# A change to a kernel

A Trainium2 kernel in Tile. Each change is traced through the code before it is run; then its result is given, and at the end why.

## The inputs

From the reference program:

~~~python
D_MODEL = 1024
BATCH = 1
SEQ = 2048
DEPTH = 1
D_MIX = D_MODEL
HEAD_DIM = 64
A_WIDTH = D_MIX // 4
A_BLOCKS = A_WIDTH // HEAD_DIM
A_BLOCK = HEAD_DIM
CONV_W = 4
LRU_C = 8.0
B_WIDTH = 3 * D_MIX // 8
B_HEADS = B_WIDTH // HEAD_DIM
B_DK = HEAD_DIM
B_DV = HEAD_DIM
B_FDIM = B_HEADS * B_DK
CHUNK = 64
C_WIDTH = D_MIX - A_WIDTH - B_WIDTH
C_HEADS = C_WIDTH // HEAD_DIM
C_HEAD = HEAD_DIM
C_LORA_W = 64
C_LORA_A = 64
C_LORA_G = 128
C_COLS = 3 * C_WIDTH + C_LORA_W + C_LORA_A + C_LORA_G
P_SIZES = (A_WIDTH, A_WIDTH, B_FDIM, B_FDIM, B_WIDTH, B_WIDTH, C_COLS)
P_WIDTH = 2 * A_WIDTH + 2 * B_FDIM + 2 * B_WIDTH + C_COLS
D_FF = -(-8 * D_MODEL // (3 * 256)) * 256
NORM_EPS = 1e-6
GN_EPS = 64e-5
kernel_name = 'hybrid_rglru_hgrn2_rwkv7_block'
_first_inputs = setup_inputs
_narrow_inputs = setup_inputs
~~~

The reference program's inputs, by name, type and shape:

~~~text
x: float32 [1, 2048, 1024]
c: float32 [1, 1024]
norm1_g: float32 [1, 1024]
norm2_g: float32 [1, 1024]
ada_w: float32 [1, 1024, 6144]
ada_b: float32 [1, 6144]
w_in: float32 [1, 1024, 3456]
conv_w: float32 [1, 4, 256]
conv_b: float32 [1, 256]
rg_w: float32 [1, 4, 64, 64]
rg_b: float32 [1, 256]
ig_w: float32 [1, 4, 64, 64]
ig_b: float32 [1, 256]
lru_lam: float32 [1, 256]
hgrn_lb: float32 [1, 384]
rwkv_mu: float32 [1, 1408]
rwkv_w0: float32 [1, 384]
rwkv_w_up: float32 [1, 64, 384]
rwkv_a0: float32 [1, 384]
rwkv_a_up: float32 [1, 64, 384]
rwkv_g_up: float32 [1, 128, 384]
rwkv_k_k: float32 [1, 384]
rwkv_k_a: float32 [1, 384]
rwkv_r_k: float32 [1, 6, 64]
rwkv_lnx_w: float32 [1, 384]
rwkv_lnx_b: float32 [1, 384]
mix_beta: float32 [1, 1024]
w_out: float32 [1, 1024, 1024]
ffn_w_gate: float32 [1, 1024, 2816]
ffn_w_up: float32 [1, 1024, 2816]
ffn_w_down: float32 [1, 2816, 1024]
final_g: float32 [1024]
~~~

## The kernel

This version passes the check below.

~~~python
from contextlib import contextmanager
from itertools import chain, islice, zip_longest
import numpy as np
import concourse.bass as bass
import concourse.tile as tile
from concourse import mybir
from concourse._compat import with_exitstack
F = mybir.dt.float32
R = mybir.dt.float32r
I8 = mybir.dt.int8
AF = mybir.ActivationFunctionType
OP = mybir.AluOpType
PSUM = bass.MemoryType.PSUM
T = 2048
D = 1024
FF = 2816
TB = 512
KC = D // 128
NB = T // TB
NF = FF // 128
NIN = 27
NCH = TB // 64
NG = TB // 128
EPS = 1e-6
GN_EPS = 64e-5
DEC = 0.6065306597126334
PCOLS = {}
IN_ORDER = (25, 26, 19, 16, 22, 7, 4, 10, 13, 0, 2, 20, 17, 23, 8, 5, 11, 14, 1, 3, 21, 18, 24, 9, 6, 12, 15)
def _param_cols():
    n = 0
    for name, k in (("c", 8), ("n1", 8), ("n2", 8), ("ada_b", 48), ("conv_w", 8), ("conv_b", 2), ("rg_b", 2),
                    ("ig_b", 2), ("lam", 2), ("lb", 3), ("mu", 11), ("w0", 3), ("a0", 3), ("k_k", 3), ("k_a", 3),
                    ("r_k", 3), ("lnx_w", 3), ("lnx_b", 3), ("beta", 8), ("final_g", 8)):
        PCOLS[name] = (n, n + k)
        n += k
    return n
NPAR = _param_cols()
@with_exitstack
def hybrid_kernel(ctx, tc, x, par, ada_w, w_in, rgw, igw, w_up, a_up, g_up, w_out,
                  w_gate, w_upf, w_down, cst, msk, out):
    nc = tc.nc
    V, A, G, PE, SP = nc.vector, nc.scalar, nc.gpsimd, nc.tensor, nc.sync
    cp = ctx.enter_context(tc.tile_pool(name="cp", bufs=1))
    dp = ctx.enter_context(tc.tile_pool(name="dp", bufs=1))
    mp = ctx.enter_context(tc.tile_pool(name="mp", bufs=1))
    pp = ctx.enter_context(tc.tile_pool(name="pp", bufs=1, space=PSUM))
    clock = {"load": 0, "feed": 1000000, "mix": 2000000, "dense": 3000000}
    levels = ["feed"]
    tc.cur_priority = clock["feed"]
    @contextmanager
    def level(name):
        clock[levels[-1]] = tc.cur_priority
        levels.append(name)
        tc.cur_priority = clock[name]
        yield
        clock[name] = tc.cur_priority
        levels.pop()
        tc.cur_priority = clock[levels[-1]]
    def act(o, i, f=AF.Copy, **k):
        return A.activation(o, i, f, **k)
    def stt(o, a, s, b, op0, op1):
        return V.scalar_tensor_tensor(o, a, s, b, op0=op0, op1=op1)
    def ts(o, a, s1, s2, op0, op1):
        return V.tensor_scalar(o, a, s1, s2, op0=op0, op1=op1)
    NBUF = {"tr": 10, "th": 8}
    def tile_of(tag, dt=F):
        return mp.tile([128, 520], dt, name=tag, bufs=NBUF[tag])
    def tr_():
        return tile_of("tr")[:, 0:TB]
    def tr65_():
        return tile_of("tr").rearrange("p (c t) -> p c t", t=65)
    def th_():
        return tile_of("th")[:, 0:TB]
    def bank(tag, bufs):
        return pp.tile([128, 512], F, name=tag, bufs=bufs)
    def pm_():
        return bank("pm", 2)
    def ph_():
        return bank("ph", 1)
    def xs_():
        return dp.tile([128, TB], F, name="xs", bufs=13)
    def parts_():
        return dp.tile([128, TB], R, name="hh", bufs=16), dp.tile([128, TB], R, name="hl", bufs=16)
    P = cp.tile([128, NPAR], F, name="P")
    SP.dma_start(P, par)
    def pc(name, i=0):
        a, b = PCOLS[name]
        assert a + i < b
        return P[:, a + i:a + i + 1]
    def pcs(name):
        a, b = PCOLS[name]
        return P[:, a:b]
    def raw_w(src):
        w = dp.tile([128, TB], F, name="wr", bufs=3)
        SP.dma_start(w[:, :src.shape[1]], src)
        return w
    cs = cp.tile([128, 8], F, name="cs")
    act(cs, pcs("c"), AF.Sigmoid)
    V.tensor_mul(cs, cs, pcs("c"))
    ab = PCOLS["ada_b"][0]
    Q = cp.tile([128, 80], F, name="Q")
    A1, B1 = Q[:, 64:72], Q[:, 72:80]
    aones = cp.tile([128, 128], R, name="aones")
    V.memset(aones.bitcast(F), 1.0)
    ones = cp.tile([128, 128], F, name="ones")
    V.memset(ones, 1.0)
    epsc = cp.tile([128, 3], F, name="epsc")
    V.memset(epsc[:, 0:1], EPS)
    V.memset(epsc[:, 1:2], GN_EPS)
    V.memset(epsc[:, 2:3], 1e-12)
    eps_n, eps_g, eps_k = epsc[:, 0:1], epsc[:, 1:2], epsc[:, 2:3]
    Q2 = cp.tile([128, 32], F, name="Q2")
    A2, B2, G1, G2 = Q2[:, 0:8], Q2[:, 8:16], Q2[:, 16:24], Q2[:, 24:32]
    ADA = {0: B1, 1: A1, 2: G1, 3: B2, 4: A2, 5: G2}
    def ada_tile(w, part, half, k):
        c = part * D + half * 512
        SP.dma_start(w, ada_w[k * 128:(k + 1) * 128, c:c + 512])
    def ada(part, half, tile, bank_, acc_, pe=()):
        h = slice(half * 4, half * 4 + 4)
        dst, o = ADA[part][:, h], ab + part * 8
        acc, p = None, None
        def product(w, x):
            for j in range(4):
                PE.matmul(p[:, j:j + 1], w[:, j * 128:(j + 1) * 128], x, start=(first and j == 0), stop=False,
                          skip_group_check=True)
        for k in range(KC):
            with level("feed"):
                w = tile()
                ada_tile(w, part, half, k)
                if k in pe:
                    first = p is None
                    p = p if p is not None else bank_()
                    product(w, cs[:, k:k + 1])
                elif acc is not None:
                    stt(acc, w, cs[:, k:k + 1], acc, OP.mult, OP.add)
                else:
                    acc = acc_()
                    ts(acc, w, cs[:, k:k + 1], None, OP.mult, OP.bypass)
            yield
        with level("feed"):
            first = p is None
            p = p if p is not None else bank_()
            product(acc, ones[:, 0:1])
            V.tensor_add(dst, p[:, 0:4], P[:, o:o + 8][:, h])
            if part in (1, 4):
                stt(dst, dst, 1.0, pcs("n1" if part == 1 else "n2")[:, h], OP.add, OP.mult)
    def ada_rest():
        for part in range(2, 6):
            for half in range(2):
                yield from ada(part, half, lambda: dp.tile([128, TB], F, name="wr", bufs=3), lambda: bank("pd", 3), xs_)
    def split(src, hi, lo):
        act(hi, src)
        G.tensor_sub(lo, src, hi.bitcast(F))
    def split_v(src, hi, lo):
        i = act(hi, src)
        V.tensor_sub(lo, src, hi.bitcast(F))
        return i
    def w_parts():
        return dp.tile([128, TB], R, name="wh", bufs=4), dp.tile([128, TB], R, name="wl", bufs=4)
    def load_w(src, fn):
        ws = []
        with level("load"):
            for c in range(0, src.shape[1], TB):
                n = min(TB, src.shape[1] - c)
                w = raw_w(src[:, c:c + n])
                hi, lo = w_parts()
                fn(w[:, :n], hi[:, :n], lo[:, :n])
                ws.append((hi, lo))
        return ws
    def project(h, *cols):
        ps = [bank("pd", 3) for ws in cols]
        tot = 3 * len(h)
        with level("dense"):
            for k, (hh, hl) in enumerate(h):
                c = slice((k % 4) * 128, (k % 4 + 1) * 128)
                for p, ws in zip(ps, cols):
                    wh, wl = ws[k // 4]
                    for n, (a, b) in enumerate(((wh, hh), (wh, hl), (wl, hh)), 3 * k):
                        PE.matmul(p, a[:, c], b, start=(n == 0), stop=(n == tot - 1))
        return ps
    def blocksum(src, p, tag):
        n = src.shape[1]
        hi = tile_of(tag, R)[:, 0:n]
        lo = tile_of(tag, R)[:, 0:n]
        p = p[:, 0:n]
        split_v(src, hi, lo)
        PE.matmul(p, bones, hi, start=True, stop=False)
        return p, PE.matmul(p, bones, lo, start=False, stop=True)
    def order(i, j):
        tc.add_manual_dep(i.ins, j.ins.name,
                          mybir.DependencyInfo(mybir.DependencyClass.NoSync, mybir.DependencyReason.DATA),
                          reason="order of issue")
    def rsqrt_of(r, p, scale, eps, table=None):
        p, mm = p
        if table is None:
            table = A.preload_act_table_set("natural_log")
            order(table, mm)
        order(act(r, p, AF.Ln, scale=scale, bias=eps), table)
        act(r, r, AF.Exp, scale=-0.5)
        return r
    def square_sum(s, t, k):
        s, last = s or (None, None)
        if last is not None:
            if s is None:
                s = last
            else:
                V.tensor_add(s, s, last)
        q = xs_()
        if k == KC - 1:
            V.tensor_mul(q, t, t)
        else:
            act(q, t, AF.Square)
        return s, q
    def rstd_of(s):
        s, last = s
        hi, lo = w_parts()
        table = A.preload_act_table_set("natural_log")
        order(table, split_v(s, hi, lo))
        p = bank("pd", 3)
        PE.matmul(p, aones, hi, start=True, stop=False)
        PE.matmul(p, aones, lo, start=False, stop=False)
        PE.matmul(p, ones, last, start=False, stop=True)
        r = dp.tile([128, TB], F, name="rstd", bufs=2)
        return rsqrt_of(r, (p, None), 1.0 / D, eps_n, table)
    def load_x(src, b, k):
        t = xs_()
        SP.dma_start(t, src[k, :, b * TB:(b + 1) * TB])
        return t
    def x_stats(bs, step):
        for b in bs:
            s = None
            for k in range(KC):
                with level("feed"):
                    s = square_sum(s, load_x(x, b, k), k)
                if k % step == step - 1:
                    yield
            with level("feed"):
                RS[b] = rstd_of(s)
    def make_h(xt, rs, gain, shift, table=None, ks=range(KC)):
        hs = []
        def low(k, t, hi, lo):
            stt(lo, t, shift[:, k:k + 1], hi.bitcast(F), OP.add, OP.subtract)
            hs.append((hi, lo))
        todo = []
        for k in ks:
            t = xs_()
            stt(t, xt(k), gain[:, k:k + 1], rs, OP.mult, OP.mult)
            hi, lo = parts_()
            i = act(hi, t, AF.Identity, bias=shift[:, k:k + 1])
            todo.append((k, t, hi, lo))
            if len(todo) > 2:
                low(*todo.pop(0))
        for a in todo:
            low(*a)
        if table is not None:
            order(A.preload_act_table_set(table), i)
        return hs
    def drain(it):
        for _ in it:
            pass
    RS = {}
    with level("feed"):
        xt, xsum = [], None
        first = zip_longest(*(ada(part, 0, tile, ph_, th_) for part, tile in ((1, tr_), (0, th_))))
        for k in range(KC):
            xt.append(load_x(x, 0, k))
            xsum = square_sum(xsum, xt[k], k)
            next(first)
        rs = rstd_of(xsum)
        drain(first)
        head = IN_ORDER[:2]
        W = {c: load_w(w_in[c], split_v) for c in head}
        h0 = make_h(lambda k: xt[k], rs, A1, B1, ks=range(4))
        drain(zip_longest(*(ada(part, 1, tile, ph_, th_, (0, 1)) for part, tile in ((1, tr_), (0, th_)))))
        h0 += make_h(lambda k: xt[k], rs, A1, B1, ks=range(4, KC))
    def norm1(b):
        with level("feed"):
            return make_h(lambda k: load_x(x, b, k), RS.pop(b), A1, B1)
    with level("mix"):
        C = mp.tile([128, 256 + 520], F, name="C")
        SP.dma_start(C, cst[:, 128:])
        ident = C[:, 0:128]
        gmask = C[:, 128:256]
        d0 = C[:, 256:776]
        M = mp.tile([128, 3, TB // 2], I8, name="M")
        for l in range(3):
            w = th_()[:, 0:TB // 2]
            SP.dma_start(w, msk[:, l * TB // 2:(l + 1) * TB // 2])
            V.tensor_copy(M[:, l, :], w)
        bones = cp.tile([128, 128], R, name="bones")
        w = th_()
        SP.dma_start(w[:, 0:128], cst[:, 0:128])
        V.tensor_copy(bones, w[:, 0:128])
        omu, nkk, oka, lb, olb = Q[:, 0:11], Q[:, 11:14], Q[:, 14:17], Q[:, 17:20], Q[:, 20:23]
        sp, nsp8, sp8 = Q[:, 24:26], Q[:, 26:28], Q[:, 28:30]
        s1, s2, s3 = Q[:, 32:35], Q[:, 35:38], Q[:, 38:41]
        ts(omu, pcs("mu"), -1.0, 1.0, OP.mult, OP.add)
        ts(nkk, pcs("k_k"), -1.0, None, OP.mult, OP.bypass)
        ts(oka, pcs("k_a"), -1.0, 1.0, OP.mult, OP.add)
        V.tensor_sub(s1, pcs("lb"), pcs("lb"))
        act(s1, s1, AF.Exp)
        V.reciprocal(s2, s1)
        V.tensor_mul(s1, s1, s2)
        V.tensor_sub(lb, s1, s1)
        ts(olb, lb, -1.0, 1.0, OP.mult, OP.add)
        act(s1[:, 0:2], pcs("lam"), AF.Abs)
        act(s1[:, 0:2], s1[:, 0:2], AF.Exp, scale=-1.0)
        ts(s2[:, 0:2], s1[:, 0:2], 1.0, None, OP.add, OP.bypass)
        act(s3[:, 0:2], s2[:, 0:2], AF.Ln)
        ts(s2[:, 0:2], s2[:, 0:2], -1.0, None, OP.add, OP.bypass)
        ts(sp, s2[:, 0:2], 0.0, None, OP.is_equal, OP.bypass)
        V.tensor_add(s2[:, 0:2], s2[:, 0:2], sp)
        V.tensor_add(s3[:, 0:2], s3[:, 0:2], sp)
        V.reciprocal(s2[:, 0:2], s2[:, 0:2])
        V.tensor_mul(s3[:, 0:2], s3[:, 0:2], s2[:, 0:2])
        V.tensor_mul(s3[:, 0:2], s3[:, 0:2], s1[:, 0:2])
        ts(s2[:, 0:2], pcs("lam"), -1.0, 0.0, OP.mult, OP.max)
        V.tensor_add(sp, s2[:, 0:2], s3[:, 0:2])
        ts(nsp8, sp, -8.0, None, OP.mult, OP.bypass)
        ts(sp8, sp, 8.0, None, OP.mult, OP.bypass)
        wau = mp.tile([128, 384], F, name="wau")
        SP.dma_start(wau[0:64], w_up)
        SP.dma_start(wau[64:128], a_up)
        gup = mp.tile([128, 384], F, name="gup")
        SP.dma_start(gup, g_up)
        rgt = mp.tile([128, 2, 128], F, name="rgt")
        igt = mp.tile([128, 2, 128], F, name="igt")
        for j in range(2):
            SP.dma_start(rgt[:, j, :], rgw[j])
            SP.dma_start(igt[:, j, :], igw[j])
    pcar = cp.tile([128, 11], F, name="pcar")
    V.memset(pcar, 0.0)
    Hc = cp.tile([128, 3, 64], F, name="Hc")
    V.memset(Hc, 0.0)
    pd = tc.dram_tile([NIN, 128, T], F, name="pd")
    yd = tc.dram_tile([KC, 128, T], F, name="yd")
    def load_p(t, c, b):
        A.dma_start(t, pd[c, :, b * TB:(b + 1) * TB])
        return t
    def shifted(b, i, t):
        p = tile_of("tr")
        V.tensor_copy(p[:, 7:8], pcar[:, i:i + 1])
        load_p(p[:, 8:520], 16 + i, b)
        V.tensor_copy(pcar[:, i:i + 1], p[:, 519:520])
        act(t, p[:, 8:520], AF.Copy, scale=omu[:, i:i + 1])
        stt(t, p[:, 7:519], pc("mu", i), t, OP.mult, OP.add)
        return t
    def lora(b):
        t1 = mp.tile([128, TB], F, name="l1", bufs=1)
        shifted(b, 9, t1)
        act(t1[0:64], t1[0:64], AF.Tanh)
        t2 = mp.tile([128, TB], F, name="l2", bufs=1)
        shifted(b, 10, t2)
        act(t2, t2, AF.Sigmoid)
        return t1, t2
    HD = ((slice(0, 64), slice(64, 128)), (slice(64, 128), slice(0, 64)))
    def c64(t):
        return t.rearrange("p (c t) -> p c t", t=64)
    def rwkv(b, pr, lr):
        cols = slice(pr * 128, (pr + 1) * 128)
        l1, l2 = lr
        k = shifted(b, 3 + pr, tr_())
        pz = pm_()
        PE.matmul(pz, wau[0:64, cols], l1[0:64], start=True, stop=True)
        sc = tr65_()
        V.memset(sc[:, :, 0:1], 0.0)
        act(sc[:, :, 1:65], c64(pz), AF.Sigmoid, bias=pc("w0", pr))
        pz = pm_()
        PE.matmul(pz, wau[64:128, cols], l1[64:128], start=True, stop=True)
        a = tr_()
        act(a, pz, AF.Sigmoid, bias=pc("a0", pr))
        cum = tr65_()
        V.tensor_tensor_scan(cum.rearrange("p c t -> p (c t)"), d0, sc.rearrange("p c t -> p (c t)"), 0.0,
                             op0=OP.mult, op1=OP.add)
        E = tr65_()
        act(E, cum, AF.Exp, scale=-DEC)
        Ei = tr_()
        act(c64(Ei), cum[:, :, 1:65], AF.Exp, scale=DEC)
        sq = tr_()
        act(sq, k, AF.Square, scale=pc("k_k", pr))
        rn = rsqrt_of(sq, blocksum(sq, pm_(), "tr"), 1.0, eps_k)
        kap = tr_()
        stt(kap, k, nkk[:, pr:pr + 1], rn, OP.mult, OP.mult)
        KG = mp.tile([128, 2, NCH, 128], F, name="KG", bufs=1)
        BK = mp.tile([128, NCH, 128], F, name="BK", bufs=1)
        GB = mp.tile([128, NCH, 128], F, name="GB", bufs=1)
        VS = mp.tile([128, 2, NCH, 64], F, name="VS", bufs=1)
        for e in range(2):
            s, o = HD[e]
            V.tensor_mul(KG[s, e, :, 0:64], c64(kap)[s], E[s, :, 0:64])
        stt(kap, kap, -1.0, a, OP.mult, OP.mult)
        for e in range(2):
            s, o = HD[e]
            V.tensor_mul(BK[s, :, e * 64:e * 64 + 64], c64(kap)[s], c64(Ei)[s])
        ts(a, a, pc("k_a", pr), oka[:, pr:pr + 1], OP.mult, OP.add)
        V.tensor_mul(k, k, a)
        for e in range(2):
            s, o = HD[e]
            V.tensor_mul(BK[s, :, 64 - e * 64:128 - e * 64], c64(k)[s], c64(Ei)[s])
        r = shifted(b, pr, tr_())
        for e in range(2):
            s, o = HD[e]
            V.tensor_mul(KG[s, e, :, 64:128], c64(r)[s], E[s, :, 1:65])
        we = mp.tile([128, NCH], F, name="we", bufs=2)
        V.tensor_copy(we, E[:, :, 64])
        stt(r, r, pc("r_k", pr), k, OP.mult, OP.mult)
        v = shifted(b, 6 + pr, tr_())
        pb, _ = blocksum(r, pm_(), "tr")
        p = pm_()
        for g in range(NG):
            PE.transpose(p[:, g * 128:(g + 1) * 128], v[:, g * 128:(g + 1) * 128], ident)
        mean = mp.tile([128, NG, 2], F, name="mean", bufs=2)
        p4 = p.rearrange("p (g e v) -> p g e v", e=2, v=64)
        V.tensor_reduce(mean, p4, axis=mybir.AxisListType.X, op=OP.add)
        for e in range(2):
            s, o = HD[e]
            for par in range(2):
                t = slice(par * 64, par * 64 + 64)
                stt(VS[o, e, par:NCH:2, :], mean[t, :, e:e + 1].to_broadcast([64, NG, 64]), -1.0 / 64, p4[t, :, e, :],
                    OP.mult, OP.add)
        bonus = v
        V.tensor_mul(bonus, v, pb)
        for q in range(0, NCH, 4):
            for e in range(2):
                s, o = HD[e]
                p = pm_()
                for c in range(q, q + 4):
                    PE.matmul(p[:, (c - q) * 128:(c - q + 1) * 128], BK[s, c, :], KG[s, e, c, :], start=True, stop=True)
                pv = p.rearrange("p (c t) -> p c t", t=128)
                V.tensor_mul(GB[s, q:q + 4, :], pv[s], gmask[s, None, :].to_broadcast([64, 4, 128]))
                V.tensor_mul(KG[o, e, q:q + 4, :], pv[o], gmask[o, None, :].to_broadcast([64, 4, 128]))
        for q in range(0, NCH, 4):
            p = pm_()
            for c in range(q, q + 4):
                PE.transpose(p[:, (c - q) * 128:(c - q + 1) * 128], BK[:, c, :], ident)
            act(BK[:, q:q + 4, :], p.rearrange("p (c t) -> p c t", t=128))
        nd = tc.dram_tile([4 * NCH, 32, 32], F, name=f"nd{b}_{pr}")
        for blk in range(4):
            b2 = blk % 2
            A.dma_start(nd[blk * NCH:(blk + 1) * NCH].rearrange("c j i -> j c i"),
                         GB[32 * blk:32 * blk + 32, :, 32 * b2:32 * b2 + 32])
        NL = mp.tile([128, 32, 32], F, name="NL", bufs=1)
        NX = mp.tile([128, 8, 32], F, name="NX", bufs=1)
        n4 = nd.rearrange("b (m g) i -> b m g i", g=4)
        for g in range(4):
            quarter = slice(32 * g, 32 * g + 32)
            A.dma_start(NL[quarter], nd)
            A.dma_start(NX[quarter], n4[:, :, g, :])
        for j in range(1, 31):
            m, n = (j + 3) // 4, 31 - j
            tmp = mp.tile([128, 72], F, name="ftmp", bufs=1)
            tv = tmp[:, :m * n].rearrange("p (c i) -> p c i", i=n)
            V.tensor_mul(tv, NX[:, 0:m, j:j + 1].to_broadcast([128, m, n]),
                         NL[:, j:j + 1, j + 1:32].to_broadcast([128, m, n]))
            V.tensor_add(NX[:, 0:m, j + 1:32], NX[:, 0:m, j + 1:32], tv)
        xd = tc.dram_tile([4 * NCH, 32, 32], F, name=f"xd{b}_{pr}")
        x4 = xd.rearrange("b (m g) i -> b m g i", g=4)
        for g in range(4):
            quarter = slice(32 * g, 32 * g + 32)
            V.memset(NX[quarter].rearrange("p m i -> p (m i)")[:, g:256:36], 1.0)
            A.dma_start(x4[:, :, g, :], NX[quarter])
        for blk in range(4):
            b2 = blk % 2
            A.dma_start(GB[32 * blk:32 * blk + 32, :, 32 * b2:32 * b2 + 32],
                         xd[blk * NCH:(blk + 1) * NCH].rearrange("c l i -> l c i"))
        XT = tr_().rearrange("p (two c t) -> p two c t", two=2, t=32)
        X1, TTt = XT[:, 0], XT[:, 1]
        for e in range(2):
            lo, up = slice(64 * e, 64 * e + 32), slice(64 * e + 32, 64 * e + 64)
            for c in range(NCH):
                V.transpose(X1[lo, c, :], GB[lo, c, 0:32])
            p = pm_()
            pv = p.rearrange("p (c t) -> p c t", t=64)
            for c in range(NCH):
                PE.matmul(pv[up, c, 0:32], GB[lo, c, 32:64], X1[lo, c, :], start=True, stop=True)
            V.tensor_copy(TTt[up], pv[up, :, 0:32])
            p = pm_()
            pv = p.rearrange("p (c t) -> p c t", t=64)
            for c in range(NCH):
                PE.matmul(pv[lo, c, 0:32], TTt[up, c, :], GB[up, c, 32:64], start=True, stop=True)
            V.tensor_copy(GB[lo, :, 32:64], pv[lo, :, 0:32])
        for e in range(2):
            s, o = HD[e]
            V.tensor_copy(VS[s, e, 0, :], Hc[s, pr, :])
        py = bank("py", 1)
        for c in range(NCH):
            pcn = pp.tile([128, 3, 64], F, name="pc", bufs=1)
            for e in range(2):
                s, o = HD[e]
                PE.matmul(pcn[s, 0, :], KG[:, e, c, 0:64], VS[:, e, c, :], start=True, stop=True)
            hw = mp.tile([128, 64], F, name="hw", bufs=2)
            w = we[:, c:c + 1]
            for e in range(2):
                s, o = HD[e]
                act(hw[s], VS[s, e, c, :], AF.Copy, scale=w[s])
            rs = mp.tile([128, 64], F, name="rs", bufs=2)
            V.tensor_copy(rs, pcn[:, 0, :])
            prev = None
            for e in range(2):
                s, o = HD[e]
                i1 = PE.matmul(pcn[s, 1, :], GB[s, c, 0:64], rs[s], start=True, stop=True)
                if prev is not None:
                    order(i1, prev)
                prev = PE.matmul(py[s, c * 64:c * 64 + 64], VS[:, e, c, :], KG[:, e, c, 64:128], start=(c == 0),
                                 stop=False, skip_group_check=True)
                order(prev, i1)
            V.tensor_copy(VS[0:64, 0, c, :], pcn[0:64, 1, :])
            V.tensor_copy(VS[64:128, 1, c, :], pcn[64:128, 1, :])
            last = None
            for e in range(2):
                s, o = HD[e]
                i1 = PE.matmul(py[s, c * 64:c * 64 + 64], VS[s, e, c, :], GB[s, c, 64:128], start=False, stop=True,
                               skip_group_check=True)
                i2 = PE.matmul(pcn[s, 2, :], BK[:, c, e * 64:e * 64 + 64], VS[:, e, c, :], start=True, stop=True)
                order(i2, i1)
                if last is not None:
                    order(i1, last)
                last = i2
            for e in range(2):
                s, o = HD[e]
                dst = VS[s, e, c + 1, :] if c + 1 < NCH else Hc[s, pr, :]
                stt(dst, pcn[s, 2, :], w[s], hw[s], OP.mult, OP.add)
        y = tr_()
        act(y, py)
        sq = tr_()
        act(sq, y, AF.Square)
        rn = rsqrt_of(sq, blocksum(sq, pm_(), "tr"), 1.0 / 64, eps_g)
        V.tensor_mul(y, y, rn)
        ts(y, y, pc("lnx_w", pr), pc("lnx_b", pr), OP.mult, OP.add)
        V.tensor_add(y, y, bonus)
        pg = pm_()
        PE.matmul(pg, gup[:, cols], l2, start=True, stop=True)
        stt(y, pg, pc("beta", 5 + pr), y, OP.mult, OP.mult)
        A.dma_start(yd[5 + pr, :, b * TB:(b + 1) * TB], y)
    Sc = cp.tile([128, 3, 64], F, name="Sc")
    V.memset(Sc, 0.0)
    def hgrn(b, pr):
        p = load_p(th_(), 7 + pr, b)
        f = th_()
        act(f, p, AF.Sigmoid)
        k = th_()
        act(k, p, AF.Sigmoid, scale=-1.0)
        ts(f, f, olb[:, pr:pr + 1], lb[:, pr:pr + 1], OP.mult, OP.add)
        ts(k, k, olb[:, pr:pr + 1], None, OP.mult, OP.bypass)
        p = load_p(th_(), 4 + pr, b)
        q = th_()
        stt(q, p, 0.125, f, OP.mult, OP.mult)
        qk = th_()
        stt(qk, p, 0.125, k, OP.mult, OP.mult)
        v = load_p(th_(), 10 + pr, b)
        pb, _ = blocksum(qk, ph_(), "th")
        od = qk
        V.tensor_mul(od, v, pb)
        pair = th_()[:, 0:TB // 2]
        VS = mp.tile([128, 2, NCH, 64], F, name="VS2", bufs=1)
        AQ = mp.tile([128, 2, NCH, 64], F, name="AQ", bufs=1)
        p = ph_()
        for g in range(NG):
            PE.transpose(p[:, g * 128:(g + 1) * 128], v[:, g * 128:(g + 1) * 128], ident)
        p4 = p.rearrange("p (g v) -> p g v", v=128)
        for e in range(2):
            s, o = HD[e]
            for par in range(2):
                act(VS[o, e, par:NCH:2, :], p4[par * 64:par * 64 + 64, :, e * 64:e * 64 + 64])
        dl = th_()
        dv, off = f, 0
        for l in range(6):
            w = 1 << l
            nb = TB // (2 * w)
            qv = q.rearrange("p (n two w) -> p n two w", two=2, w=w)
            kv = k.rearrange("p (n two w) -> p n two w", two=2, w=w)
            ev = dv.rearrange("p (n two) -> p n two", two=2)
            if l == 0:
                V.tensor_mul(pair, qv[:, :, 1, 0], kv[:, :, 0, 0])
                pb, _ = blocksum(pair, ph_(), "th")
                vv, ov = (a.rearrange("p (n two) -> p n two", two=2) for a in (v, od))
                V.tensor_mul(pair, vv[:, :, 0], pb)
                V.tensor_add(ov[:, :, 1], ov[:, :, 1], pair)
            elif l < 4:
                p = (ph_(),) * 2
                nc_ = 32 // w
                for c in range(NCH):
                    for e in range(2):
                        s, o = HD[e]
                        PE.matmul(p[e][o, c * 32:c * 32 + 32], k[s, c * 64:c * 64 + 64],
                                  qv[s, c * nc_:(c + 1) * nc_, 1, :], start=True, stop=True)
                for e in range(2):
                    s, o = HD[e]
                    if l == 1:
                        V.memset(AQ[o, e], 0.0)
                    A_ = AQ[o, e].rearrange("p c t -> p (c t)").rearrange("p (n two w) -> p n two w", two=2, w=w)
                    V.copy_predicated(A_[:, :, 1, :], M[o, l - 1, :].rearrange("p (n w) -> p n w", w=w),
                                      p[e][o, 0:TB // 2].rearrange("p (n w) -> p n w", w=w))
            else:
                p = (ph_(),) * 2
                for c in range(NCH):
                    for j in range(0, 64, 2 * w):
                        for e in range(2):
                            s, o = HD[e]
                            PE.matmul(p[e][o.start + j:o.start + j + w, c * w:c * w + w],
                                      k[s, c * 64 + j:c * 64 + j + w],
                                      q[s, c * 64 + j + w:c * 64 + j + 2 * w], start=True, stop=True)
                for e in range(2):
                    for j in range(0, 64, 2 * w):
                        o = slice(HD[e][1].start + j, HD[e][1].start + j + w)
                        V.tensor_copy(AQ[o, e, :, j + w:j + 2 * w],
                                      p[e][o, 0:NCH * w].rearrange("p (c t) -> p c t", t=w))
            V.tensor_mul(qv[:, :, 1, :], qv[:, :, 1, :], ev[:, :, 0:1].to_broadcast([128, nb, w]))
            V.tensor_mul(kv[:, :, 0, :], kv[:, :, 0, :], ev[:, :, 1:2].to_broadcast([128, nb, w]))
            nd = dl[:, off:off + nb]
            V.tensor_mul(nd, ev[:, :, 0], ev[:, :, 1])
            dv, off = nd, off + nb
        for e in range(2):
            s, o = HD[e]
            act(AQ[s, e], c64(q)[s])
        KT = c64(th_())
        p = ph_()
        for g in range(NG):
            PE.transpose(p[:, g * 128:(g + 1) * 128], k[:, g * 128:(g + 1) * 128], ident)
        p4 = p.rearrange("p (g v) -> p g v", v=128)
        for e in range(2):
            s, o = HD[e]
            for par in range(2):
                act(KT[o, par:NCH:2, :], p4[par * 64:par * 64 + 64, :, e * 64:e * 64 + 64])
        for e in range(2):
            s, o = HD[e]
            p = ph_()
            for c in range(NCH):
                PE.matmul(p[s, c * 64:c * 64 + 64], KT[o, c, :], VS[o, e, c, :], start=True, stop=True)
            V.tensor_copy(VS[s, e, 0, :], Sc[s, pr, :])
            for c in range(NCH):
                dst = VS[s, e, c + 1, :] if c + 1 < NCH else Sc[s, pr, :]
                stt(dst, VS[s, e, c, :], dv[s, c:c + 1], p[s, c * 64:c * 64 + 64], OP.mult, OP.add)
        po = ph_()
        for e in range(2):
            s, o = HD[e]
            for c in range(NCH):
                PE.matmul(po[s, c * 64:c * 64 + 64], VS[:, e, c, :], AQ[:, e, c, :], start=True, stop=True)
        V.tensor_add(od, od, po)
        sq = th_()
        act(sq, od, AF.Square)
        rn = rsqrt_of(sq, blocksum(sq, ph_(), "th"), 1.0 / 64, eps_n)
        V.tensor_mul(od, od, rn)
        p = load_p(th_(), 13 + pr, b)
        sg = th_()
        act(sg, p, AF.Sigmoid)
        V.tensor_mul(sg, p, sg)
        stt(od, od, pc("beta", 2 + pr), sg, OP.mult, OP.mult)
        A.dma_start(yd[2 + pr, :, b * TB:(b + 1) * TB], od)
    ccar = cp.tile([128, 2, 3], F, name="ccar")
    V.memset(ccar, 0.0)
    hcar = cp.tile([128, 2], F, name="hcar")
    V.memset(hcar, 0.0)
    def rglru(b, j):
        up = tile_of("th")
        V.tensor_copy(up[:, 5:8], ccar[:, j, :])
        load_p(up[:, 8:520], j, b)
        V.tensor_copy(ccar[:, j, :], up[:, 517:520])
        up = up[:, 5:520]
        u = th_()
        ts(u, up[:, 0:TB], pc("conv_w", j), pc("conv_b", j), OP.mult, OP.add)
        for i in range(1, 4):
            stt(u, up[:, i:i + TB], pc("conv_w", 2 * i + j), u, OP.mult, OP.add)
        p = ph_()
        PE.matmul(p, rgt[:, j, :], u, start=True, stop=True)
        r = th_()
        act(r, p, AF.Sigmoid, bias=pc("rg_b", j))
        p = ph_()
        PE.matmul(p, igt[:, j, :], u, start=True, stop=True)
        i_ = th_()
        act(i_, p, AF.Sigmoid, bias=pc("ig_b", j))
        V.tensor_mul(u, u, i_)
        th = i_
        act(th, r, AF.Tanh, scale=sp8[:, j:j + 1])
        a = th_()
        act(a, r, AF.Exp, scale=nsp8[:, j:j + 1])
        act(r, a, AF.Square)
        stt(th, r, 1.0, th, OP.add, OP.mult)
        act(th, th, AF.Sqrt)
        if b == 0:
            V.memset(th[:, 0:1], 1.0)
        V.tensor_mul(u, u, th)
        y = th_()
        V.tensor_tensor_scan(y, a, u, hcar[:, j:j + 1], op0=OP.mult, op1=OP.add)
        V.tensor_copy(hcar[:, j:j + 1], y[:, TB - 1:TB])
        p = load_p(th_(), 2 + j, b)
        g = th_()
        act(g, p, AF.Square)
        ts(g, g, 0.044715, 1.0, OP.mult, OP.add)
        V.tensor_mul(g, p, g)
        act(g, g, AF.Sigmoid, scale=1.5957691216057308)
        V.tensor_mul(g, p, g)
        V.tensor_mul(y, y, g)
        sq = th_()
        act(sq, y, AF.Square)
        rn = rsqrt_of(sq, blocksum(sq, ph_(), "th"), 1.0 / 64, eps_n)
        stt(y, y, pc("beta", j), rn, OP.mult, OP.mult)
        A.dma_start(yd[j, :, b * TB:(b + 1) * TB], y)
    def w_in_products(h, cols, side):
        n = 0
        while n < len(cols):
            cs_ = cols[n:n + 2] if n == 0 and len(h) == 1 else cols[n:n + 1]
            ws = [W.pop(c) if c in W else load_w(w_in[c], split_v) for c in cs_]
            for i, b in enumerate(h):
                for j, (c, p) in enumerate(zip(cs_, project(h[b], *ws))):
                    with level("feed"):
                        t = xs_()
                        if (n + i + j) % 2:
                            act(t, p)
                        else:
                            V.tensor_copy(t, p)
                        SP.dma_start(pd[c, :, b * TB:(b + 1) * TB], t)
                    next(side, None)
            n += len(cs_)
    def mixers(b):
        with level("mix"):
            lr = lora(b)
            rwkv(b, 0, lr)
            hgrn(b, 0)
            rglru(b, 0)
            rwkv(b, 1, lr)
            hgrn(b, 1)
            rglru(b, 1)
            rwkv(b, 2, lr)
            hgrn(b, 2)
    def load_y(b):
        ys = []
        for k in range(KC):
            t = load_x(yd, b, k)
            y = parts_()
            split(t, *y)
            ys.append(y)
        return ys
    def w_out_products(b, ys, before):
        x1, s = [], None
        for d in range(KC):
            ws = load_w(w_out[d], split_v)
            t = load_x(x, b, d)
            p, = project(ys, ws)
            stt(t, p, G1[:, d:d + 1], t, OP.mult, OP.add)
            if d == 0:
                before()
            s = square_sum(s, t, d)
            x1.append(t)
        return x1, rstd_of(s)
    def ffn_up(h, f):
        if f:
            p, = project(h, load_w(w_gate[f], split_v))
        else:
            p, pu = project(h, load_w(w_gate[f], split_v), load_w(w_upf[f], split_v))
        t = xs_()
        act(t, p, AF.Silu)
        if f:
            pu, = project(h, load_w(w_upf[f], split_v))
        V.tensor_mul(t, pu, t)
        g = parts_()
        split(t, *g)
        return g
    def ffn(b, x1, rs):
        h = make_h(lambda k: x1[k], rs, A2, B2, "silu_and_others")
        gs, s, ys = [], None, None
        for f0 in range(0, NF, 4):
            n = min(4, NF - f0)
            while len(gs) < min(f0 + n + (2 if f0 + n + 2 >= NF else 1), NF):
                gs.append(ffn_up(h, len(gs)))
            if len(gs) == NF and ys is None and b + 1 < NB:
                ys = load_y(b + 1)
            for d in range(KC):
                p, = project(gs[f0:f0 + n], load_w(w_down[d][:, f0 * 128:(f0 + n) * 128], split_v))
                stt(x1[d], p, G2[:, d:d + 1], x1[d], OP.mult, OP.add)
                if f0 + n == NF:
                    s = square_sum(s, x1[d], d)
        def final_norm():
            rs = rstd_of(s)
            for d in range(KC):
                with level("dense"):
                    stt(x1[d], x1[d], pc("final_g", d), rs, OP.mult, OP.mult)
                    SP.dma_start(out[d, :, b * TB:(b + 1) * TB], x1[d])
        return ys, final_norm
    side = ada_rest()
    NT = 4
    for b0 in range(0, NB, 2):
        h = {b0: norm1(b0) if b0 else h0}
        if b0 + 1 < NB:
            nh = 8 if b0 == 0 else 3
            head, rest = IN_ORDER[:nh], IN_ORDER[nh:-NT]
            ahead = x_stats([b0 + 1] if b0 == 0 else [], 2)
            w_in_products(h, head, chain(ahead, side))
            drain(ahead)
            h1 = {b0 + 1: norm1(b0 + 1)}
            w_in_products(h1, head, side)
            h.update(h1)
            ahead = x_stats(range(b0 + 2, min(b0 + 4, NB)), 1)
            w_in_products(h, rest, chain(islice(side, 16), ahead, side))
            drain(ahead)
            w_in_products({b0: h[b0]}, IN_ORDER[-NT:], side)
            w_in_products(h1, IN_ORDER[-NT:], side)
        else:
            w_in_products(h, IN_ORDER, side)
    drain(side)
    mixers(0)
    with level("feed"):
        ys, before = load_y(0), lambda: None
    for b in range(NB):
        if b + 1 < NB:
            mixers(b + 1)
        with level("feed"):
            ys, before = ffn(b, *w_out_products(b, ys, before))
    before()
def _arrays(inputs):
    f = {k: np.asarray(v) for k, v in inputs.items()}
    cols = {"c": f["c"], "n1": f["norm1_g"], "n2": f["norm2_g"], "ada_b": f["ada_b"], "conv_w": f["conv_w"],
            "conv_b": f["conv_b"], "rg_b": f["rg_b"], "ig_b": f["ig_b"], "lam": f["lru_lam"], "lb": f["hgrn_lb"],
            "mu": f["rwkv_mu"], "w0": f["rwkv_w0"], "a0": f["rwkv_a0"], "k_k": f["rwkv_k_k"], "k_a": f["rwkv_k_a"],
            "r_k": f["rwkv_r_k"], "lnx_w": f["rwkv_lnx_w"], "lnx_b": f["rwkv_lnx_b"], "beta": f["mix_beta"],
            "final_g": f["final_g"]}
    par = np.concatenate([cols[n].reshape(-1, 128) for n in PCOLS], axis=0).T
    def chunks(w):
        k, n = w.shape
        return w.reshape(k // 128, 128, n // 128, 128).transpose(2, 1, 0, 3).reshape(n // 128, 128, k)
    def diag(w):
        o = np.zeros((2, 128, 128), w.dtype)
        for j in range(2):
            o[j, :64, :64] = w[2 * j]
            o[j, 64:, 64:] = w[2 * j + 1]
        return o
    cst = np.zeros((128, 384 + 520), np.float32)
    i = np.arange(128)
    same = (i[:, None] // 64 == i[None, :] // 64).astype(np.float32)
    cst[:, 128:256] = np.eye(128)
    cst[:, 0:128] = same
    s, t = (i % 64)[:, None], np.arange(64)[None, :]
    cst[:, 256:320] = s < t
    cst[:, 320:384] = s <= t
    cst[:, 384:] = (np.arange(520) % 65 != 0)[None, :]
    msk = []
    for l in range(1, 4):
        m = ((s < t) & (((s ^ t) >> l) == 1)).reshape(128, 64 >> (l + 1), 2, 1 << l)[:, :, 1, :].reshape(128, 1, 32)
        msk.append(np.tile(m, (1, NCH, 1)).reshape(128, TB // 2))
    msk = np.concatenate(msk, axis=1).astype(np.float32)
    a = {"x": f["x"][0].T.reshape(KC, 128, T), "par": par, "ada_w": f["ada_w"][0],
         "w_in": chunks(f["w_in"][0]), "rgw": diag(f["rg_w"][0]), "igw": diag(f["ig_w"][0]),
         "w_up": f["rwkv_w_up"][0], "a_up": f["rwkv_a_up"][0], "g_up": f["rwkv_g_up"][0], "w_out": chunks(f["w_out"][0]),
         "w_gate": chunks(f["ffn_w_gate"][0]), "w_upf": chunks(f["ffn_w_up"][0]), "w_down": chunks(f["ffn_w_down"][0]),
         "cst": cst, "msk": msk}
    return {k: np.ascontiguousarray(v) for k, v in a.items()}
def kernel(**inputs):
    import concourse.bacc as bacc
    from concourse.bass_utils import run_bass_kernel_spmd
    nc = bacc.Bacc("TRN2", target_bir_lowering=False, num_devices=1)
    arrays = {f"in_{k}": v for k, v in _arrays(inputs).items()}
    args = [nc.dram_tensor(k, v.shape, mybir.dt.from_np(v.dtype), kind="ExternalInput").ap()
            for k, v in arrays.items()]
    args.append(nc.dram_tensor("out", (KC, 128, T), F, kind="ExternalOutput").ap())
    with tile.TileContext(nc) as tc:
        hybrid_kernel(tc, *args)
    r = run_bass_kernel_spmd(nc, [arrays], core_ids=[0])
    return np.ascontiguousarray(r.results[0]["out"].reshape(D, T).T).reshape(1, T, D)
~~~

## The check

Each version is built for the chip and then run in the instruction-level simulator with its race detector on. The run must end, and the outputs must be finite and agree with the reference within bounds. A version can fail by a data race, a semaphore race, a deadlock, NaN or inf, wrong values, a read of memory that it has not written, or a refusal by the build. The simulator fills memory that was never written with NaN and refuses most reads of bytes that still belong to an earlier tile. Tile gives a tile its slot at its first write; tiles of one tag take their slots in the order in which the code first writes them, while other ready work may be reordered; a deadlock over slots is found when the kernel is built.

## Change 1, to the kernel above

~~~diff
--- before.py
+++ after.py
@@ -92,8 +92,18 @@
         return P[:, a:b]
     def raw_w(src):
         w = dp.tile([128, TB], F, name="wr", bufs=3)
-        SP.dma_start(w[:, :src.shape[1]], src)
+        i = SP.dma_start(w[:, :src.shape[1]], src)
+        if w_after:
+            order(i, w_after.pop())
         return w
+    w_after, marked = [], []
+    def mark(*i):
+        marked.extend(i)
+        return marked[-1:]
+    def order(i, j):
+        tc.add_manual_dep(i.ins, j.ins.name,
+                          mybir.DependencyInfo(mybir.DependencyClass.NoSync, mybir.DependencyReason.DATA),
+                          reason="order of issue")
     cs = cp.tile([128, 8], F, name="cs")
     act(cs, pcs("c"), AF.Sigmoid)
     V.tensor_mul(cs, cs, pcs("c"))
@@ -114,7 +124,8 @@
     ADA = {0: B1, 1: A1, 2: G1, 3: B2, 4: A2, 5: G2}
     def ada_tile(w, part, half, k):
         c = part * D + half * 512
-        SP.dma_start(w, ada_w[k * 128:(k + 1) * 128, c:c + 512])
+        mark(SP.dma_start(w, ada_w[k * 128:(k + 1) * 128, c:c + 512]))
+        return w
     def ada(part, half, tile, bank_, acc_, pe=()):
         h = slice(half * 4, half * 4 + 4)
         dst, o = ADA[part][:, h], ab + part * 8
@@ -125,8 +136,7 @@
                           skip_group_check=True)
         for k in range(KC):
             with level("feed"):
-                w = tile()
-                ada_tile(w, part, half, k)
+                w = tile(k)
                 if k in pe:
                     first = p is None
                     p = p if p is not None else bank_()
@@ -147,7 +157,8 @@
     def ada_rest():
         for part in range(2, 6):
             for half in range(2):
-                yield from ada(part, half, lambda: dp.tile([128, TB], F, name="wr", bufs=3), lambda: bank("pd", 3), xs_)
+                yield from ada(part, half, lambda k: ada_tile(dp.tile([128, TB], F, name="wr", bufs=3), part, half, k),
+                               lambda: bank("pd", 3), xs_)
     def split(src, hi, lo):
         act(hi, src)
         G.tensor_sub(lo, src, hi.bitcast(F))
@@ -186,10 +197,6 @@
         split_v(src, hi, lo)
         PE.matmul(p, bones, hi, start=True, stop=False)
         return p, PE.matmul(p, bones, lo, start=False, stop=True)
-    def order(i, j):
-        tc.add_manual_dep(i.ins, j.ins.name,
-                          mybir.DependencyInfo(mybir.DependencyClass.NoSync, mybir.DependencyReason.DATA),
-                          reason="order of issue")
     def rsqrt_of(r, p, scale, eps, table=None):
         p, mm = p
         if table is None:
@@ -198,22 +205,22 @@
         order(act(r, p, AF.Ln, scale=scale, bias=eps), table)
         act(r, r, AF.Exp, scale=-0.5)
         return r
-    def square_sum(s, t, k):
+    def square_sum(s, t, k, tile=None):
         s, last = s or (None, None)
         if last is not None:
             if s is None:
                 s = last
             else:
-                V.tensor_add(s, s, last)
-        q = xs_()
+                (G if tile else V).tensor_add(s, s, last)
+        q = (tile or xs_)()
         if k == KC - 1:
             V.tensor_mul(q, t, t)
         else:
             act(q, t, AF.Square)
         return s, q
-    def rstd_of(s):
+    def rstd_of(s, parts=None):
         s, last = s
-        hi, lo = w_parts()
+        hi, lo = (parts or w_parts)()
         table = A.preload_act_table_set("natural_log")
         order(table, split_v(s, hi, lo))
         p = bank("pd", 3)
@@ -222,29 +229,33 @@
         PE.matmul(p, ones, last, start=False, stop=True)
         r = dp.tile([128, TB], F, name="rstd", bufs=2)
         return rsqrt_of(r, (p, None), 1.0 / D, eps_n, table)
-    def load_x(src, b, k):
-        t = xs_()
-        SP.dma_start(t, src[k, :, b * TB:(b + 1) * TB])
+    def load_x(src, b, k, tile=None):
+        t = (tile or xs_)()
+        mark(SP.dma_start(t, src[k, :, b * TB:(b + 1) * TB]))
         return t
-    def x_stats(bs, step):
+    def x_stats(bs, step, xtile=None, qtile=None, parts=None):
         for b in bs:
             s = None
             for k in range(KC):
                 with level("feed"):
-                    s = square_sum(s, load_x(x, b, k), k)
+                    t = load_x(x, b, k, xtile)
+                    if xtile is not None:
+                        X[b, k] = t
+                    s = square_sum(s, t, k, qtile)
                 if k % step == step - 1:
                     yield
             with level("feed"):
-                RS[b] = rstd_of(s)
-    def make_h(xt, rs, gain, shift, table=None, ks=range(KC)):
+                RS[b] = rstd_of(s, parts)
+    def make_h(xt, rs, gain, shift, table=None, ks=range(KC), over=True):
         hs = []
         def low(k, t, hi, lo):
             stt(lo, t, shift[:, k:k + 1], hi.bitcast(F), OP.add, OP.subtract)
             hs.append((hi, lo))
         todo = []
         for k in ks:
-            t = xs_()
-            stt(t, xt(k), gain[:, k:k + 1], rs, OP.mult, OP.mult)
+            x_ = xt(k)
+            t = x_ if over else xs_()
+            stt(t, x_, gain[:, k:k + 1], rs, OP.mult, OP.mult)
             hi, lo = parts_()
             i = act(hi, t, AF.Identity, bias=shift[:, k:k + 1])
             todo.append((k, t, hi, lo))
@@ -258,24 +269,36 @@
     def drain(it):
         for _ in it:
             pass
-    RS = {}
+    RS, X = {}, {}
     with level("feed"):
-        xt, xsum = [], None
-        first = zip_longest(*(ada(part, 0, tile, ph_, th_) for part, tile in ((1, tr_), (0, th_))))
+        xsum = None
+        xt = [load_x(x, 0, k) for k in range(KC)]
+        w_after[:] = mark()
+        tiles = {}
         for k in range(KC):
-            xt.append(load_x(x, 0, k))
+            for part, tile in ((1, tr_), (0, th_)):
+                tiles[part, 0, k] = ada_tile(tile(), part, 0, k)
+        for k in range(KC):
+            for part, tag in ((1, "hh"), (0, "hl")):
+                tiles[part, 1, k] = ada_tile(dp.tile([128, TB], F, name=tag, bufs=16), part, 1, k)
+        for k in range(KC):
             xsum = square_sum(xsum, xt[k], k)
-            next(first)
         rs = rstd_of(xsum)
-        drain(first)
+        def shift_and_scale(half, pe):
+            drain(zip_longest(*(ada(part, half, lambda k, part=part: tiles[part, half, k], pm_, xs_, pe)
+                                for part in (1, 0))))
+        shift_and_scale(0, (0,2,4))
         head = IN_ORDER[:2]
         W = {c: load_w(w_in[c], split_v) for c in head}
+        w_after[:] = mark()
         h0 = make_h(lambda k: xt[k], rs, A1, B1, ks=range(4))
-        drain(zip_longest(*(ada(part, 1, tile, ph_, th_, (0, 1)) for part, tile in ((1, tr_), (0, th_)))))
+        ahead = x_stats([1], 8, tr_, th_, lambda: (tile_of("th", R)[:, 0:TB], tile_of("th", R)[:, 0:TB]))
+        next(ahead)
+        shift_and_scale(1, (0,1))
         h0 += make_h(lambda k: xt[k], rs, A1, B1, ks=range(4, KC))
     def norm1(b):
         with level("feed"):
-            return make_h(lambda k: load_x(x, b, k), RS.pop(b), A1, B1)
+            return make_h(lambda k: X.pop((b, k), None) or load_x(x, b, k), RS.pop(b), A1, B1)
     with level("mix"):
         C = mp.tile([128, 256 + 520], F, name="C")
         SP.dma_start(C, cst[:, 128:])
@@ -731,15 +754,16 @@
             split(t, *y)
             ys.append(y)
         return ys
-    def w_out_products(b, ys, before):
+    NXS = (8, 2, 4, 4)
+    def x1_tile(b, d):
+        return xs_() if d < NXS[b] else dp.tile([128, TB], F, name="hh" if d % 2 else "hl", bufs=16)
+    def w_out_products(b, ys):
         x1, s = [], None
         for d in range(KC):
             ws = load_w(w_out[d], split_v)
-            t = load_x(x, b, d)
+            t = load_x(x, b, d, lambda: x1_tile(b, d))
             p, = project(ys, ws)
             stt(t, p, G1[:, d:d + 1], t, OP.mult, OP.add)
-            if d == 0:
-                before()
             s = square_sum(s, t, d)
             x1.append(t)
         return x1, rstd_of(s)
@@ -756,15 +780,20 @@
         g = parts_()
         split(t, *g)
         return g
-    def ffn(b, x1, rs):
-        h = make_h(lambda k: x1[k], rs, A2, B2, "silu_and_others")
-        gs, s, ys = [], None, None
-        for f0 in range(0, NF, 4):
-            n = min(4, NF - f0)
+    CHUNKS = (4, 4, 4, 4, 4, 2)
+    def ffn(b, x1, rs, before):
+        h = make_h(lambda k: x1[k], rs, A2, B2, "silu_and_others", over=False)
+        gs, s, ys, after = [], None, None, None
+        for i, n in enumerate(CHUNKS):
+            f0 = sum(CHUNKS[:i])
             while len(gs) < min(f0 + n + (2 if f0 + n + 2 >= NF else 1), NF):
                 gs.append(ffn_up(h, len(gs)))
+                if len(gs) == 1:
+                    before()
             if len(gs) == NF and ys is None and b + 1 < NB:
                 ys = load_y(b + 1)
+            if f0 + n == NF and ys is not None:
+                after = w_out_products(b + 1, ys)
             for d in range(KC):
                 p, = project(gs[f0:f0 + n], load_w(w_down[d][:, f0 * 128:(f0 + n) * 128], split_v))
                 stt(x1[d], p, G2[:, d:d + 1], x1[d], OP.mult, OP.add)
@@ -776,16 +805,16 @@
                 with level("dense"):
                     stt(x1[d], x1[d], pc("final_g", d), rs, OP.mult, OP.mult)
                     SP.dma_start(out[d, :, b * TB:(b + 1) * TB], x1[d])
-        return ys, final_norm
+        return after, final_norm
     side = ada_rest()
     NT = 4
     for b0 in range(0, NB, 2):
-        h = {b0: norm1(b0) if b0 else h0}
-        if b0 + 1 < NB:
-            nh = 8 if b0 == 0 else 3
+        h = {b0: h0}
+        if True:
+            nh = 4 if b0 == 0 else 4
             head, rest = IN_ORDER[:nh], IN_ORDER[nh:-NT]
-            ahead = x_stats([b0 + 1] if b0 == 0 else [], 2)
-            w_in_products(h, head, chain(ahead, side))
+            ahead = ahead if b0 == 0 else iter(())
+            w_in_products(h, head, ahead)
             drain(ahead)
             h1 = {b0 + 1: norm1(b0 + 1)}
             w_in_products(h1, head, side)
@@ -794,18 +823,20 @@
             w_in_products(h, rest, chain(islice(side, 16), ahead, side))
             drain(ahead)
             w_in_products({b0: h[b0]}, IN_ORDER[-NT:], side)
+            if b0 + 2 < NB:
+                h0 = norm1(b0 + 2)
+            if b0 + 2 >= NB:
+                drain(side)
+                mixers(0)
+                with level("feed"):
+                    after = w_out_products(0, load_y(0))
             w_in_products(h1, IN_ORDER[-NT:], side)
-        else:
-            w_in_products(h, IN_ORDER, side)
-    drain(side)
-    mixers(0)
-    with level("feed"):
-        ys, before = load_y(0), lambda: None
+    before = lambda: None
     for b in range(NB):
         if b + 1 < NB:
             mixers(b + 1)
         with level("feed"):
-            ys, before = ffn(b, *w_out_products(b, ys, before))
+            after, before = ffn(b, *after, before)
     before()
 def _arrays(inputs):
     f = {k: np.asarray(v) for k, v in inputs.items()}
~~~

### Trace

1. Diff by hunk.
   - `raw_w`: a NoSync edge from a weight load to the last marked DMA. `mark` and `w_after` are new, and `order` moves up.
   - `ada_tile` returns `w`; `ada` takes `tile(k)`.
   - `square_sum`, `rstd_of`, `load_x` and `x_stats` take optional tile makers. With one, the add goes to GpSimd.
   - `make_h` writes over its x tile unless `over=False`.
   - Prologue: 32 ada tiles loaded ahead in tags tr, th, hh, hl; accumulators in xs; banks in pm. Block 1's x goes in tr, its squares and split parts in th.
   - Epilogue: `x1_tile` spreads x1 over xs, hh and hl. `w_out_products(b+1)` moves into `ffn(b)`, and `before()` moves behind the first `ffn_up`. `mixers(0)` and `w_out_products(0)` precede block 3's last four columns.

2. Names. Does `for part, tile in` at function level hide the module `tile`? Inside `hybrid_kernel` only `tc.tile_pool`, `mp.tile` and the like appear, and `tile.TileContext` is in `kernel`. No use breaks. `w_after` and `order` are bound before the first `raw_w` call, which is in `W = {...}`. The lambda binds `part=part`, and `half` is the argument of `shift_and_scale`.

3. Order edges. `order(i, j)` puts i after j, as `order(table, mm)` does. The first `w_after` holds x load 7, which takes one of 13 xs slots at once. The second holds the hl load with k=7, the eighth of 16 hl slots. Neither target waits on a weight, so no cycle forms.

4. Ada tiles. tr takes 8 of 10, th 8 of 8, hh 8 of 16, hl 8 of 16. `h0` takes 4 + 4 hh and hl, reaching 16 exactly. `norm1(1)` needs 8 more of each, freed by the readers in `shift_and_scale(1, (0,1))`, which come earlier in the code. All 32 tiles are loaded by `ada_tile` under the key later read, `tiles[part, half, k]`.

5. PSUM in `ada` with `pe=(0,2,4)`. At k=0 `first` is True, so j=0 has start=True and clears the bank's bits; j=1..3 find clear bits and overwrite. At k=2 `first` is False and all four accumulate. k=1 makes acc, and k=3, 5, 6, 7 add into it. The last `product(acc, ones)` adds with start=False. Each part has its own pm bank of two, and the second half waits for `V.tensor_add` to free them. The Trainium skill's PSUM page says that a matmul without `first_mm` overwrites where the bit is clear and adds where it is set, so four columns under one clear give the right sums.

6. xs in the prologue: 8 xt, then s, last and a new q, then two accumulators. After the norm sum, 8+2+2 = 12 of 13. `make_h` in place adds none. Do its overwrites come too early? `xt[k]` is read by `square_sum` before, and `stt(t, x_, ...)` is elementwise on the same address; Tile tracks the write after the read.

7. `x_stats([1], 8, ...)`: the first `next` runs k=0..7 and yields at k=7; `RS[1]` is made at the next `next`, inside `w_in_products(h, head, ahead)`, before `norm1(1)`. X tiles in tr: two free slots, then six freed by part 1's half 0 readers, which precede. th: s, last and a new q, then four setup tiles, then two parts; at most 8 with releases ahead. The split parts come from th because `W` holds all four wh and wl slots, so no circle through wh. GpSimd's `tensor_add` has SBUF operands only.

8. `X.pop((b, k), None) or load_x(...)`: for b=1 a written tr tile, for b=2 and 3 None and a load. The page says nothing of an access pattern's truth value, and an ordinary object is true.

9. Column loops. Head is 4, rest 19, last 4: 27 in all for each block. Block 0's weights of 25 and 26 come from `W`. 19 columns by two blocks give 38 steps, past 16 side steps and 16 `x_stats` steps; `drain(ahead)` makes RS[2] and RS[3]. `norm1(2)` takes hh slots of h[0], whose last reader precedes; `norm1(3)` takes those of block 1, whose last four columns precede. rstd has 2 slots: RS[2], RS[3].

10. The early `mixers(0)` reads pd block 0, all 27 columns written in the b0=0 pass. `drain(side)` fills G1, B2, A2 and G2 before `w_out_products(0)`. hh: block 3's h 8 plus ys 8 = 16, with h[2] already finished. Block 3's weights queue behind w_out's, but `mixers(0)` needs none of them.

11. Block 0's ffn. xs: x1 8 (NXS[0]=8). At the last chunk, x1(1) takes 2 xs, 3 hh and 3 hl; with s, last and q that is 13. `rstd_of` frees its two before block 0's own squares take 2 or 3. hh: gs 2 + ys 8 + 3 = 13.

12. Start of ffn(1): 8 + 2 + 2 = 12 xs held, and `make_h(over=False)` writes t0, t1, t2 before `low(0)` in the code. Does one free slot deadlock? t1 waits for t0, whose readers are its `act` and `low(0)`; neither depends on t1, and they write hh and hl tiles that come first in their tags. Other ready work may go ahead, so the loop runs slowly with one slot. The first `ffn_up` also needs one xs, then `before()` needs none and frees x1(0) and its sums.

13. hh in ffn(1): x1 3 + h 8 + gs 16..20 = 16. gs 21's parts come after its two `project` calls, the last readers of h, so h frees for them. Then `load_y(2)`: 3 + 6 + 8 = 17, one too many. The eighth ys tile waits for gs 16..19, freed by the down products of chunk 4, later in the code. Those need gs, w_down, pd banks and x1, none made from ys, and no hh tile is first written among them. Ready work may pass, so this closes too.

14. Blocks 2 and 3: x1 2 hh; 2+8+6 = 16 and 2+6+8 = 16; x1(3) adds 2 to 2+2+8 = 14. xs: 4+4+3 = 11. ffn(2) start: hh 8+3+2+1 = 14. Chunks sum to 22, and the last sets `f0 + n == NF`. rstd: rs(b+1) and final_norm's, two slots.

15. Values: x1(b+1) uses load x, project, G1 as before; `final_norm` reads its own s and x1 by closure; b=3 returns None and the last `before()` writes block 3. float32 tiles in hh have the 2048 bytes of the float32r ones.

16. Weighing: no missing writer, no unordered pair and no cycle was found. The riskiest access is the eighth ys tile of block 2 in a full hh tag, closed by the chunk 4 products being independent of ys. Next is the single xs slot in `make_h`, closed by `low(0)` not needing t1. Forecast: passes, with a slot deadlock as the remaining doubt.

Verdict before the run: it passes the check (chance of passing: 77 in 100).

### Result

The version passed the check.

## Why change 1 passed

A near version deadlocked:

~~~text
DeadlockException: Deadlock detected!
Tile AQ_6159 (needed by I-6200, InstMemset from kernel.py::592) is waiting for a slot of tag 'AQ' (without tag= or offset=, a tile's tag is its name) of pool 'mp' (bufs=1); all of that tag's slots are held by AQ_5355.
Tile wr_559 (needed by I-560, InstDMACopy from kernel.py::95) is waiting for a slot of tag 'wr' (without tag= or offset=, a tile's tag is its name) of pool 'dp' (bufs=3); all of that tag's slots are held by wr_513, wr_519, wr_553.
[cut]
~~~

From that version to this one (the hunks that bear on the fault; 10 others are left out):

~~~diff
--- before.py
+++ after.py
@@ -212,7 +219,7 @@
             act(q, t, AF.Square)
         return s, q
-    def rstd_of(s):
+    def rstd_of(s, parts=None):
         s, last = s
-        hi, lo = w_parts()
+        hi, lo = (parts or w_parts)()
         table = A.preload_act_table_set("natural_log")
         order(table, split_v(s, hi, lo))
@@ -225,17 +232,20 @@
     def load_x(src, b, k, tile=None):
         t = (tile or xs_)()
-        SP.dma_start(t, src[k, :, b * TB:(b + 1) * TB])
+        mark(SP.dma_start(t, src[k, :, b * TB:(b + 1) * TB]))
         return t
-    def x_stats(bs, step, xtile=None, qtile=None):
+    def x_stats(bs, step, xtile=None, qtile=None, parts=None):
         for b in bs:
             s = None
             for k in range(KC):
                 with level("feed"):
-                    s = square_sum(s, load_x(x, b, k, xtile), k, qtile)
+                    t = load_x(x, b, k, xtile)
+                    if xtile is not None:
+                        X[b, k] = t
+                    s = square_sum(s, t, k, qtile)
                 if k % step == step - 1:
                     yield
             with level("feed"):
-                RS[b] = rstd_of(s)
-    def make_h(xt, rs, gain, shift, table=None, ks=range(KC)):
+                RS[b] = rstd_of(s, parts)
+    def make_h(xt, rs, gain, shift, table=None, ks=range(KC), over=True):
         hs = []
         def low(k, t, hi, lo):
@@ -259,24 +270,34 @@
         for _ in it:
             pass
-    RS = {}
+    RS, X = {}, {}
     with level("feed"):
         xsum = None
-        first = zip_longest(*(ada(part, 0, tile, ph_, th_) for part, tile in ((1, tr_), (0, th_))))
         xt = [load_x(x, 0, k) for k in range(KC)]
+        w_after[:] = mark()
+        tiles = {}
+        for k in range(KC):
+            for part, tile in ((1, tr_), (0, th_)):
+                tiles[part, 0, k] = ada_tile(tile(), part, 0, k)
+        for k in range(KC):
+            for part, tag in ((1, "hh"), (0, "hl")):
+                tiles[part, 1, k] = ada_tile(dp.tile([128, TB], F, name=tag, bufs=16), part, 1, k)
         for k in range(KC):
             xsum = square_sum(xsum, xt[k], k)
-            if k > 3:
-                next(first)
         rs = rstd_of(xsum)
-        drain(first)
+        def shift_and_scale(half, pe):
+            drain(zip_longest(*(ada(part, half, lambda k, part=part: tiles[part, half, k], pm_, xs_, pe)
+                                for part in (1, 0))))
+        shift_and_scale(0, (0,2,4))
         head = IN_ORDER[:2]
         W = {c: load_w(w_in[c], split_v) for c in head}
+        w_after[:] = mark()
         h0 = make_h(lambda k: xt[k], rs, A1, B1, ks=range(4))
-        drain(zip_longest(*(ada(part, 1, tile, ph_, th_, (0, 1)) for part, tile in ((1, tr_), (0, th_)))))
+        ahead = x_stats([1], 8, tr_, th_, lambda: (tile_of("th", R)[:, 0:TB], tile_of("th", R)[:, 0:TB]))
+        next(ahead)
+        shift_and_scale(1, (0,1))
         h0 += make_h(lambda k: xt[k], rs, A1, B1, ks=range(4, KC))
-    drain(x_stats([1], 1, tr_, th_))
     def norm1(b):
         with level("feed"):
-            return make_h(lambda k: load_x(x, b, k), RS.pop(b), A1, B1)
+            return make_h(lambda k: X.pop((b, k), None) or load_x(x, b, k), RS.pop(b), A1, B1)
     with level("mix"):
         C = mp.tile([128, 256 + 520], F, name="C")
@@ -779,13 +806,15 @@
                     stt(x1[d], x1[d], pc("final_g", d), rs, OP.mult, OP.mult)
                     SP.dma_start(out[d, :, b * TB:(b + 1) * TB], x1[d])
-        return ys, final_norm
+        return after, final_norm
     side = ada_rest()
     NT = 4
     for b0 in range(0, NB, 2):
-        h = {b0: norm1(b0) if b0 else h0}
-        if b0 + 1 < NB:
-            nh = 4 if b0 == 0 else 3
+        h = {b0: h0}
+        if True:
+            nh = 4 if b0 == 0 else 4
             head, rest = IN_ORDER[:nh], IN_ORDER[nh:-NT]
-            w_in_products(h, head, iter(()))
+            ahead = ahead if b0 == 0 else iter(())
+            w_in_products(h, head, ahead)
+            drain(ahead)
             h1 = {b0 + 1: norm1(b0 + 1)}
             w_in_products(h1, head, side)
~~~

Easiest place to break: `rstd_of` for block 1, which splits its sum into two parts and then writes a `pd` bank. `head` loads two columns of two pieces each, so `W` fills all four `wh` and all four `wl` slots until their `project` calls.

The near version ran `drain(x_stats([1], 1, tr_, th_))` before any `w_in_products`, with `hi, lo = w_parts()`. Those parts needed a fifth slot, free only after `project`. But `project` first writes `pd` banks that come after this one in the code, and a tag's tiles are first written in code order (a stated rule of the builder). That bank waits for `hi`: a cycle.

The message shows it from behind. Likely `wr_513`, `wr_519` and `wr_553` are later weight loads whose splits cannot get `wh` slots, so `wr_559` waits. Likely `AQ` is work far downstream, stuck in turn; the printed part of the message names neither the `wh` tag nor the bank.

Here two things break the cycle. The parts come from `th` through `(parts or w_parts)()`. With step 8, `next(ahead)` stops before `rstd_of`, which resumes inside `w_in_products(h, head, ahead)`, after both `W` columns are projected. Either alone seems enough; not run separately. The original kernel had only the second, through `chain(ahead, side)`.

On a chip. No chip run of this version is shown, and a pass in the simulator leaves that open.

The trace in hindsight. The forecast was right. Step 7 decided it: parts from `th`, "so no circle through wh". It left out the `pd` bank that closes that circle.

Step 7 is false in one clause: "because `W` holds all four wh and wl slots". When RS[1] is made, `W.pop(c)` and `project` have already run for both head columns, so `W` is empty; it held all four in the near version.

Step 9 has a false clause too: "`drain(ahead)` makes RS[2] and RS[3]". After the 16 side steps, the 25th of its 38 column steps makes RS[2] and the 33rd makes RS[3], both inside `w_in_products`, so that `drain(ahead)` finds nothing left. The verdict does not depend on it.

Step 8 rested on a guess about an access pattern's truth value. The result settles the single free xs slot of step 12 and the 17 hh tiles of step 13 (3 + 6 + 8): the build found no deadlock. Step 16 ranked step 13 as riskiest, though the near failure lay in step 7.

To carry over. When a prefetch holds every slot of a tag until a later consumer, check each tile of that tag placed between them, and whether its user also comes first in a tag, such as a PSUM bank, that the consumer needs.
